# Mixed SSD and attention block followed by a product-key expert layer

A Trainium2 kernel in raw Bass, and a series of changes to it. Each change is traced through the code, then its result is given.

The kernel mixes 512 tokens through an SSD branch, a stick-breaking attention and a memory attention, adds the residual, and then applies a product-key expert layer. Weight blocks stream through an eight-slot ring, and the PSUM banks are shared by numbered jobs with full and free semaphores. For the first 128 tokens the gpsimd queue gathers the chosen expert rows into `urow` slots, and the vector engine takes their dot products. For the other 384 tokens all experts are computed densely with operands split into high and low parts, and the gates are scattered into `gates_d`, a DRAM scratch that sync zeroes first. Each engine runs its own queue, and explicit semaphore counts order the queues against each other.

## The inputs

The reference program's inputs, by name, type and shape:

~~~text
x: float32 [1, 512, 1024]
mem: float32 [1, 256, 1024]
norm1_g: float32 [1, 1024]
w_in: float32 [1, 1024, 2438]
conv_w: float32 [1, 4, 640]
conv_b: float32 [1, 640]
dt_bias: float32 [1, 6]
a_log: float32 [1, 6]
d_skip: float32 [1, 6]
ssd_norm_g: float32 [1, 384]
sb_out_g: float32 [1, 384]
mem_norm_g: float32 [1, 1024]
w_mem_kv: float32 [1, 1024, 512]
mq_norm_g: float32 [1, 64]
mk_norm_g: float32 [1, 64]
mem_out_g: float32 [1, 256]
w_out: float32 [1, 1024, 1024]
norm2_g: float32 [1, 1024]
peer_wq: float32 [1, 1024, 1024]
peer_keys: float32 [1, 8, 2, 128, 64]
peer_u: float32 [1, 16384, 1024]
peer_v: float32 [1, 16384, 1024]
~~~

## The kernel

This version passes the check below. Parts that the changes do not touch are left out, as marked.

~~~python
from contextlib import ExitStack
import numpy as np
import concourse.bass as bass
from concourse import mybir
F32 = mybir.dt.float32
F32R = mybir.dt.float32r
U32 = mybir.dt.uint32
ALU = mybir.AluOpType
ACT = mybir.ActivationFunctionType
AX = mybir.AxisListType
P = 128
D = 1024
DC = D // P
T = 512
NT = T // P
M = 256
MT = M // P
HD = 64
SSD_H, SSD_G, CONV = 6, 2, 4
HPG = SSD_H // SSD_G
SSD_W = SSD_H * HD
CONV_CH = SSD_W + 2 * SSD_G * HD
SC, CC = SSD_W // P, CONV_CH // P
SB_H, SB_W = 6, 384
MEM_H, MEM_W = 4, 256
EPS = 1e-6
PH = 8
NK = 128
TOPK = 16
HK = PH * TOPK
NE = NK * NK
TG = P
TD = T - TG
DT = TD // P
NEG = -3.0e38
CHUNKS = ([("xbc", SSD_W + P * i) for i in range(CC)]
          + [("q", SSD_W + CONV_CH + SSD_H + P * i) for i in range(3)]
          + [("k", SSD_W + CONV_CH + SSD_H + SB_W + P * i) for i in range(3)]
          + [("v", SSD_W + CONV_CH + SSD_H + 2 * SB_W + P * i) for i in range(3)]
          + [("z", P * i) for i in range(3)]
          + [("qm", SSD_W + CONV_CH + SSD_H + 3 * SB_W + P * i) for i in range(2)]
          + [("mk", P * i) for i in range(2)] + [("mv", MEM_W + P * i) for i in range(2)])
CHUNK_OF = {}
for _n, (_kind, _) in enumerate(CHUNKS):
    CHUNK_OF.setdefault(_kind, _n)
LAST_USE = [{"v": f"v{NT - 1}", "mv": f"mv{MT - 1}"}.get(kind, f"{kind}{n - CHUNK_OF[kind]}")
            for n, (kind, _) in enumerate(CHUNKS)]
DT_COL = SSD_W + CONV_CH
SPLIT = [n for n, (kind, _) in enumerate(CHUNKS) if n >= 2 and kind in ("xbc", "q", "k", "z", "qm")]
RING = 8
R_SCORES = [0, 2, 9, None]
PASSES = NK // 4
UR = 8
LOWERED = [8, 28, 28, 28]
DOTTED = [0, 16, 14, 14]
TICKS = 40
SOFT_TICK = 33
AHEAD = 2
def lowered_at(t, tick):
    first = 20 if t == 0 else 0
    return sum(LOWERED[:t]) + LOWERED[t] * min(max(tick - first, 0), TICKS - first) // (TICKS - first)
SOFT_AT = [lowered_at(t, SOFT_TICK) + 1 for t in range(NT)]
LAST_U = [0, 4, 8, 14, 20, PASSES]
ZERO_AT = list(range(RING, RING + 16, 2))
SB_AT = (0, 512, 1024, 896)
SB_N = 1280
STEPS = [("ssd", 0, 0), ("mem", 0, 0), ("mem", 0, 1), ("ssd", 0, 1), ("mem", 0, 2), ("mem", 0, 3), ("mem", 0, 4),
         ("ssd", 0, 2), ("mem", 1, 0), ("mem", 1, 1), ("ssd", 0, 3), ("mem", 1, 2), ("mem", 1, 3), ("mem", 1, 4)]
def turned_at(t):
    return [t - 2] if 2 <= t < NT else [NT - 2, NT - 1] if t == NT else []
def step_jobs(kind, c, t):
    if kind == "ssd":
        return [f"{a}{t}" for a in ("tr", "cb", "dec", "segA", "segB", "ea", "st")
                if not (a == "ea" and t == 0) and not (a == "st" and t == NT - 1)]
    return ([f"sc{c}{t}"] if t < NT else []) + [f"pT{c}{u}" for u in turned_at(t)] + ([f"ym{c}"] if t == NT else [])
JOBS = (["xbc0", "xbc1", "ssqx", "xbc2", "rowx", "xbc3", "xbc4", "dt"] + [f"q{i}" for i in range(3)]
        + [f"k{i}" for i in range(3)] + [f"v{i}" for i in range(NT)] + [f"z{i}" for i in range(3)]
        + [f"qm{i}" for i in range(2)] + ["ssqm", "mk0", "mk1", "rowm", "mv0", "mv1", "mkss0", "mkss1", "qmss"]
        + [name for kind, c, t in STEPS for name in step_jobs(kind, c, t)]
        + ["y0", "y1", "y2", "ssqy", "ssqym"])
JOB = {name: n for n, name in enumerate(JOBS)}
def trunk(nc, xT_d, x_d, memT_d, wch_d, wdt_d, par_d, dtb_d, alog_d, g2row_d, wout_d, wq_d, keys_d,
          uT_d, u_d, v_d, out_d):
    gates_d = nc.dram_tensor("gates_scratch", [NK, P, TD], F32).ap()
    acts_d = nc.dram_tensor("acts_scratch", [NK, P, TD], F32).ap()
    x1_d = nc.dram_tensor("x1_scratch", [P, NT, D], F32).ap()
    ctx = ExitStack()
    with ctx:
        def sem(name):
            return ctx.enter_context(nc.semaphore(name))
        def sb(name, shape, dt=F32, where=ctx):
            return where.enter_context(nc.sbuf_tensor(name, shape, dt))
        psum = ctx.enter_context(nc.psum_tensor("psum", [P, 8, 512], F32))
        ident, ones = sb("ident", [P, P]), sb("ones", [P, P])
        rowid = sb("rowid", [P, DT])
        iota16 = sb("iota16", [P, TOPK])
        eps = sb("eps", [P, 2])
        par = sb("par", [P, 64])
        rowr2, rq = sb("rowr2", [P, NT]), sb("rq", [P, 16])
        mstat = sb("mstat", [P, 4, 2 * NT, 2])
        h2T = sb("h2T", [P, DC, T])
        wring = sb("wring", [P, RING, DC, P])
        eidx = sb("eidx", [P, HK], U32)
        gate0 = sb("gate0", [P, HK])
        blocks_hi = ExitStack()
        bhi = sb("bhi", [P, 2, DC, P], F32R, where=blocks_hi)
        blocks_hi.close()
        h2row = sb("h2row", [P, 2, D])
        xT = h2T
        g1p, gmp = par[:, 0:8], par[:, 8:16]
        convw, convb = par[:, 16:36], par[:, 36:41]
        dskip, ssdg, sbg = par[:, 41:44], par[:, 44:47], par[:, 47:50]
        memg, mqg, mkg = par[:, 50:52], par[:, 52:53], par[:, 53:54]
        first = ExitStack()
        xparts = ExitStack()
        xhi = sb("xhi", [P, DC, T], F32R, where=xparts)
        xparts.close()
        x1 = sb("x1", [P, NT, D], where=first)
        upto = sb("upto", [P, P], where=first)
        after = sb("after", [P, P], where=first)
        from_on = sb("from_on", [P, P], where=first)
        halves = sb("halves", [P, P], where=first)
        one = ExitStack()
        xg = sb("xg", [P, DC, T], where=one)
        ymix = xg
        qT, kT = sb("qT", [P, 3, T], where=one), sb("kT", [P, 3, T], where=one)
        vrow = sb("vrow", [P, NT, SB_W], where=one)
        wdt = sb("wdt", [P, DC, SSD_H], where=one)
        dtb, alog = sb("dtb", [P, SSD_H], where=one), sb("alog", [P, SSD_H], where=one)
        rsB = sb("rsB", [P, T], where=one)
        rowr = sb("rowr", [P, 16], where=one)
        onea = ExitStack()
        memT = sb("memT", [P, DC, M], where=onea)
        rmB = sb("rmB", [P, M], where=onea)
        zT = sb("zT", [P, SC, T], where=onea)
        cin = sb("cin", [P, CC, T + CONV - 1], where=onea)
        xcT = sb("xcT", [P, CC, T], where=onea)
        sq = sb("sq", [P, 2, T], where=onea)
        qmT, qsq = sb("qmT", [P, 2, T], where=onea), sb("qsq", [P, 2, T], where=onea)
        mkT, mksq = sb("mkT", [P, 2, M], where=onea), sb("mksq", [P, 2, M], where=onea)
        mvrow = sb("mvrow", [P, MT, MEM_W], where=onea)
        dts = sb("dts", [P, 5, NT, SSD_H], where=onea)
        gk = sb("gk", [P, 1], where=onea)
        lower = ExitStack()
        xlo, blo = sb("xlo", [P, DC, T], F32R, where=lower), sb("blo", [P, 2, DC, P], F32R, where=lower)
        lower.close()
        xn = sb("xn", [P, NT, 4 * P], where=onea)
        dec, wdd = sb("dec", [P, NT, 12], where=onea), sb("wdd", [P, SSD_H], where=onea)
        sega = sb("sega", [P, 2, SSD_H, P], where=onea)
        adtb = sb("adtb", [P, 2, SSD_H, HD], where=onea)
        cbm = sb("cbm", [P, SSD_G, P], where=onea)
        xdd = sb("xdd", [P, SSD_H, HD], where=onea)
        cdec = sb("cdec", [P, NT, HPG, P], where=onea)
        state = sb("state", [P, NT, HPG, HD], where=onea)
        yg = sb("yg", [P, SC, T], where=onea)
        zeros = yg[:, 0, 0:TD]
        pr = sb("pr", [P, 3, 2, M], where=onea)
        pT = h2row[:].rearrange("p a (b n) -> p a b n", b=2)
        lm = x1[:, 0:3, :].rearrange("p a b -> p (a b)").rearrange("p (t h l) -> p t h l", t=NT, h=SSD_H)
        onea.close()
        oneb = ExitStack()
# ... lines 162 to 173 left out
        uhi, ulo = sb("uhi", [P, 4, DC, P], F32R), sb("ulo", [P, 4, DC, P], F32R)
        hhi, hlo = sb("hhi", [P, DC, TD], F32R), sb("hlo", [P, DC, TD], F32R)
        uraw = h2T[:].rearrange("p c t -> p (c t)").rearrange("p (s c e) -> p s c e", s=4, c=DC)
        sidx = sb("sidx", [P, DT, HK], U32)
        sgate = sb("sgate", [P, DT, HK])
        dots, wrow = sb("dots", [P, HK]), sb("wrow", [P, HK])
        urow = [wring[:, k].rearrange("p c n -> p (c n)") for k in range(UR)]
        act_s = sb("act_s", [P, 4, TD])
        zr = sb("zr", [P, 512], F32R)
        two = ExitStack()
# ... lines 184 to 202 left out
        vhi, vlo = sb("vhi", [P, 4, D], F32R), sb("vlo", [P, 4, D], F32R)
        aring, gring = sb("aring", [P, 4, TD]), sb("gring", [P, 4, TD])
        wf = sb("wf", [P, 2, TD])
        whi, wlo = sb("whi", [P, 4, TD], F32R), sb("wlo", [P, 4, TD], F32R)
        acc0 = sb("acc0", [P, D])
        x1b = h2T[:].rearrange("p c t -> p (c t)").rearrange("p (t d) -> p t d", d=D)
        class Signals(dict):
            def __missing__(self, name):
                self[name] = sem(name)
                return self[name]
# ... lines 213 to 223 left out
        def bank(name):
            return psum[:, JOB[name] % 8, :]
        def full(eng, name):
            eng.wait_ge(job_full[JOB[name] % 8], JOB[name] // 8 + 1)
        def free(ins, name):
            ins.then_inc(job_free[JOB[name] % 8], 1)
        def chain(eng, sm_):
            n = [0]
            def link(ins):
                ins.then_inc(sm_, 1)
                n[0] += 1
                eng.wait_ge(sm_, n[0])
            return link
        def freed(eng, name):
            eng.wait_ge(job_free[JOB[name] % 8], JOB[name] // 8 + 1)
        block = ctx.enter_context(nc.Block())
        @block.sync
        def _(sp):
            sp.dma_start(par[:], par_d).then_inc(s["par_in"], 16)
            sp.dma_start(xT[:, 0:2, :], xT_d[:, 0:2, :]).then_inc(s["xT_in0"], 16)
            sp.dma_start(wring[:, 0, :, :], wch_d[0]).then_inc(w_in[0], 16)
            sp.dma_start(xT[:, 2:8, :], xT_d[:, 2:8, :]).then_inc(s["xT_in1"], 16)
            for n in range(1, len(CHUNKS)):
                if n >= RING:
                    full(sp, LAST_USE[n - RING])
                sp.dma_start(wring[:, n % RING, :, :], wch_d[n]).then_inc(w_in[n % RING], 16)
                if n == 1:
                    sp.dma_start(wdt[:], wdt_d).then_inc(s["wdt_in"], 16)
                    sp.dma_start(dtb[:], dtb_d).then_inc(s["wdt_in"], 16)
                    sp.dma_start(alog[:], alog_d).then_inc(s["wdt_in"], 16)
                if n == 5:
                    sp.dma_start(memT[:], memT_d).then_inc(s["memT_in"], 16)
                if n == RING:
                    sp.wait_ge(s["consts"], 1)
                if n in ZERO_AT:
                    rows = NK * P // (P * len(ZERO_AT))
                    sp.dma_start(gates_d.rearrange("(p i) j t -> p (i j) t", p=P)[:, rows * ZERO_AT.index(n):rows * (ZERO_AT.index(n) + 1), :],
                                 zeros.unsqueeze(1).broadcast_to([P, rows, TD])).then_inc(s["gates_zero"], 16)
            for n in range(len(CHUNKS) - RING, len(CHUNKS)):
                full(sp, LAST_USE[n])
            sp.dma_start(wring[:].rearrange("p a b c -> p (a b c)").rearrange("p (c n) -> p c n", c=DC),
                         wq_d.rearrange("(c p) n -> p c n", p=P)).then_inc(s["wq_in"], 16)
            sp.wait_ge(s["ymix_ready"], 5)
            sp.dma_start(wout[:], wout_d.rearrange("(c p) n -> p c n", p=P)).then_inc(s["wout_in"], 16)
            sp.dma_start(x1[:], x_d.rearrange("(t p) d -> p t d", p=P)).then_inc(s["x_in"], 16)
            sp.dma_start(g2row[:], g2row_d).then_inc(s["g2_in"], 16)
            sp.wait_ge(s["h2row_ready"], NT)
            sp.dma_start(keysT[:], keys_d).then_inc(s["keys_in"], 16)
            sp.dma_start(x1_d, x1[:]).then_inc(s["x1_stored"], 16)
            for k in range(4):
                sp.sem_inc(act_stored[k], 16)
            sp.wait_ge(s["pq_full"], 2)
            sp.wait_ge(s["hlo_ready"], 1)
            def load_u(k, i):
                sp.dma_start(uraw[:, k], uT_d[i]).then_inc(u_in[k], 16)
            def store_act(k, i):
                sp.wait_ge(s["act_ready"], i + 3)
                sp.dma_start(acts_d[i], act_s[:, k, :]).then_inc(act_stored[k], 16)
            def pass_u(q):
                for k in range(4):
                    if not (isinstance(q, int) and q == PASSES - 1):
                        sp.wait_ge(s["u_split"], 4 * q + (k + 1))
                        sp.sem_inc(s["slot_go"], 1)
                        load_u(k, 4 * q + (k + 4))
                    if not (isinstance(q, int) and q == 0 and k == 0):
                        store_act((k - 1) % 4, 4 * q + (k - 1))
            def load_v(k, i):
                sp.dma_start(vraw[:, k, :], v_d[i]).then_inc(v_in[k], 16)
            def load_w(k, i):
                sp.dma_start(gring[:, k, :], gates_d[i]).then_inc(g_in[k], 16)
                sp.dma_start(aring[:, k, :], acts_d[i]).then_inc(a_in[k], 16)
            for k in range(4):
                load_u(k, k)
            pass_u(0)
            a = (sum(LOWERED) + 8) // 4
            with sp.Fori(1, a) as q:
                pass_u(q)
            sp.wait_ge(s["routed_ready"], NT)
            for k in range(4):
                load_v(k, k)
            with sp.Fori(a, PASSES - 2) as q:
# ... lines 305 to 331 left out
        def _(pool):
            link = chain(pool, s["pchain"])
            g = nc.gpsimd
            link(g.memset(zeros, 0.0))
            link(g.memset(ones[:], 1.0))
            link(g.memset(eps[:, 0:1], EPS))
# ... lines 338 to 382 left out
                                        pattern=[[1, P]], channel_multiplier=-1).then_inc(s["nkm_ready"], 1)
                if h:
                    pool.wait_ge(s["sb_w"], h)
                    for a in diag:
                        v_ = wt[:, (h - 1) % 2, a:a + P]
                        g.affine_select(out=v_, in_=v_, compare_op=ALU.is_gt, fill=0.0, base=0,
                                        pattern=[[1, P]], channel_multiplier=-1).then_inc(s["sb_wm"], 1)
            def gather(table, n, used, at):
                k = n % UR
                if n >= UR:
                    pool.wait_ge(row_in[k], 16 * (n // UR))
                    pool.wait_ge(s[used], at)
                g.indirect_dma_start(urow[k], None, table, bass.IndirectOffsetOnAxis(eidx[:, n % HK:n % HK + 1], 0)).then_inc(row_in[k], 16)
            gathered = [0]
            def gather_u(upto_):
                while gathered[0] < min(upto_, HK):
                    gather(u_d, gathered[0], "dot_ready", gathered[0] - UR + 1)
                    gathered[0] += 1
            flat = gates_d.rearrange("i j (t o) -> (i j t) o", o=1)
            def add_gates(tt, h):
                if h:
                    pool.wait_ge(added[tt][(h - 1) % 2], 16 * TOPK * ((h - 1) // 2 + 1))
                for k in range(TOPK * h, TOPK * (h + 1)):
                    g.indirect_dma_start(flat, bass.IndirectOffsetOnAxis(sidx[:, tt, k:k + 1], 0), sgate[:, tt, k:k + 1], None,
                                         compute_op=ALU.add).then_inc(added[tt][h % 2], 16)
            pool.wait_ge(s["eidx_ready"], 1)
            pool.wait_ge(s["gates_zero"], 16 * len(ZERO_AT))
            gather_u(UR + DOTTED[1] - 2)
            for t in range(1, NT):
                pool.wait_ge(s["routed_ready"], t + 1)
                n = gathered[0]
                for h in range(PH):
                    add_gates(t - 1, h)
                    if t < NT - 1:
                        gather_u(n + DOTTED[t + 1] * (h + 1) // PH)
                    else:
                        gather_u(n + 4 * (h + 1))
            gather_u(HK)
            v_rows = v_d.rearrange("i e d -> (i e) d")
            for j in range(UR):
                k = j % UR
                pool.wait_ge(row_in[k], 16 * (HK // UR + j // UR))
                pool.wait_ge(s["dot_ready"], HK - UR + j + 1)
                g.indirect_dma_start(urow[k], None, v_rows, bass.IndirectOffsetOnAxis(eidx[:, j:j + 1], 0)).then_inc(row_in[k], 16)
            for j in range(UR, HK):
                gather(v_rows, HK + j, "vrow_free", j - UR + 5)
        @block.tensor
        def _(pe):
            def mm(out, lhsT, rhs, start=True, stop=True):
                return nc.tensor.matmul(out, lhsT, rhs, start=start, stop=stop)
            def job(name):
                n = JOB[name]
                if n >= 8:
                    pe.wait_ge(job_free[n % 8], n // 8)
                return bank(name)
            other_rows = chain(pe, s["rows_done"])
            def done(ins, name):
                ins.then_inc(job_full[JOB[name] % 8], 1)
            def chunk(n):
                pe.wait_ge(w_in[n % RING], 16 * (n // RING + 1))
                return wring[:, n % RING, :, :]
            def squares(name, ready, width):
                o = job(name)
                for c in range(DC):
                    pe.wait_ge(s[ready], c + 1)
                    last = mm(o[:, 0:width], ones[:], sq[:, c % 2, 0:width], c == 0, c == DC - 1)
                    if c < DC - 1:
                        last.then_inc(s["sq_used"], 1)
                    else:
                        done(last, name)
            def to_rows(name, all_name, scales, tiles):
                o = job(name)
                freed(pe, all_name)
                for t in range(tiles):
                    last = mm(o[:, t:t + 1], scales[0:1, t * P:(t + 1) * P], ones[0:1, 0:1])
                done(last, name)
# ... lines 459 to 477 left out
            def tokens(name, t, n, count, lhs):
                o = job(name)
                for i in range(count):
                    chunk(n + i)
                a = n % RING
                for c in range(DC):
                    last = mm(o[:, 0:count * P], lhs[:, c, t * P:(t + 1) * P], wring[:, a:a + count, c, :],
                              c == 0, c == DC - 1)
                done(last, name)
# ... lines 487 to 624 left out
            for b in range(8):
                pe.wait_ge(job_free[b], len([n for n in range(len(JOBS)) if n % 8 == b]))
            zb = psum[:, 0:3, :].rearrange("p b n -> p (b n)")
            sbk = psum[:, 3:6, :].rearrange("p b n -> p (b n)")
            def scores(h):
                if h:
                    pe.wait_ge(s["z_read"], h)
                e, c = h % 2, h // 2
                for j in range(NT):
                    last = mm(zb[:, SB_AT[j]:SB_AT[j] + T - j * P], kT[HD * e:HD * (e + 1), c, j * P:(j + 1) * P],
                              qT[HD * e:HD * (e + 1), c, j * P:T])
                last.then_inc(s["z_full"], 1)
            def kept(h):
                pe.wait_ge(s["nkm_ready"], 4 * (h + 1))
                if h:
                    pe.wait_ge(s["arg_ready"], h)
                for j in range(NT):
                    for i in range(j, NT):
                        last = mm(sbk[:, SB_AT[j] + (i - j) * P:SB_AT[j] + T - j * P],
                                  (from_on if i == j else ones)[:], nk[:, h % 2, SB_AT[i]:SB_AT[i] + T - i * P],
                                  i == j, i == NT - 1)
                last.then_inc(s["kept_full"], 1)
            def values(h):
                pe.wait_ge(s["sb_wm"], 4 * (h + 1))
                e, c = h % 2, h // 2
                if c == 2 and e == 0:
                    pe.wait_ge(s["ysb_ready"], 1)
                for j in range(NT):
                    last = mm(psum[HD * e:HD * (e + 1), 6 + c % 2, j * P:T], vrow[:, j, HD * h:HD * (h + 1)],
                              wt[:, h % 2, SB_AT[j]:SB_AT[j] + T - j * P], j == 0, j == NT - 1)
                last.then_inc(s["av_full"], 1)
# ... lines 656 to 662 left out
            def project(n, channels_):
                t, half = divmod(n, 2)
                for c in channels_:
                    last = mm(psum[:, 1 + n % 4, :], ymix[:, c, t * P:(t + 1) * P],
                              wout[:, c, half * 512:(half + 1) * 512], c == 0, c == 5)
                return last
# ... lines 669 to 725 left out
            def up(k, i):
                pe.wait_ge(s["uhi_ready"], i + 1)
                pe.wait_ge(s["act_ready"], i + 1)
                out = psum[:, k % 2, 0:TD]
                for c in range(DC):
                    mm(out, uhi[:, k, c, :], hhi[:, c, :], c == 0, False)
                    mm(out, uhi[:, k, c, :], hlo[:, c, :], False, False)
                pe.wait_ge(s["u_split"], i + 1)
                for c in range(DC):
                    last = mm(out, ulo[:, k, c, :], hhi[:, c, :], False, c == DC - 1)
                last.then_inc(s["p1_done"], 1)
            def ups(a, b):
                if a == b:
                    return
                with pe.Fori(a, b) as q:
                    for k in range(4):
                        up(k, 4 * q + k)
            pe.sem_inc(s["p1_done"], 4)
            key_scores(0)
            pe.wait_ge(s["hlo_ready"], 1)
            for h in range(PH):
                pe.wait_ge(s["wqhi_ready"], h + 1)
                if h < 4:
                    pe.wait_ge(s["sco_ready"], h + 1)
                if h >= 4:
                    pe.wait_ge(s["pq_ready"], 2 + h - 3)
                out = psum[:, 4 + h % 4, 0:TD]
                for c in range(DC):
                    mm(out, wqhi[:, h % 2, c, :], hhi[:, c, :], c == 0, False)
                    mm(out, wqhi[:, h % 2, c, :], hlo[:, c, :], False, False)
                pe.wait_ge(s["wqlo_ready"], h + 1)
                for c in range(DC):
                    last = mm(out, wqlo[:, h % 2, c, :], hhi[:, c, :], False, c == DC - 1)
                last.then_inc(s["pq_full"], 1)
            pe.wait_ge(s["pq_ready"], PH + 2)
            a = 0
            for t in range(1, NT):
                ups(a, R_SCORES[t - 1])
                key_scores(t)
                a = R_SCORES[t - 1]
            ups(a, PASSES - 1)
            pe.wait_ge(s["sco_ready"], 4 * NT)
            pe.wait_ge(s["zero_ready"], 1)
            for b in range(2, 8):
                mm(psum[:, b, :], zr[:, 0:P], zr[:])
            pe.sem_inc(s["p2_done"], 4)
            def down(k, i):
                pe.wait_ge(s["v_split"], i + 1)
                pe.wait_ge(s["w_ready"], i + 5)
                for t in range(DT):
                    for l_, r_ in ((whi, vhi), (whi, vlo), (wlo, vhi)):
                        for half in range(2):
                            last = nc.tensor.matmul(psum[:, 2 + 2 * t + half, :], l_[:, k, t * P:(t + 1) * P],
                                                    r_[:, k, half * 512:(half + 1) * 512], start=False, stop=True,
                                                    skip_group_check=True)
                last.then_inc(s["p2_done"], 1)
            for n, (a, b) in enumerate(zip(LAST_U, LAST_U[1:])):
                if n < 4:
                    up(n, NK - 4 + n)
                with pe.Fori(a, b) as q:
                    for k in range(4):
                        down(k, 4 * q + k)
        @block.scalar
        def _(act):
            a_ = nc.scalar.activation
            link = chain(act, s["achain"])
            def exp_ln_tables():
                act.preload_act_table_set("natural_log_exp_and_others")
            exp_ln_tables()
            for c in range(DC):
                act.wait_ge(s["xg_ready"], c + 1)
                a_(xhi[:, c, :], xg[:, c, :], ACT.Copy).then_inc(s["xhi_ready"], 1)
            for c in range(DC):
                act.wait_ge(s["xT_in0" if c < 2 else "xT_in1"], 16)
                if c >= 2:
                    act.wait_ge(s["sq_used"], c - 1)
                a_(sq[:, c % 2, :], xT[:, c, :], ACT.Square).then_inc(s["sqx_ready"], 1)
            act.wait_ge(s["consts"], 1)
            full(act, "ssqx")
# ... lines 805 to 864 left out
            def turned(n):
                c, t = divmod(n, NT)
                full(act, f"pT{c}{t}")
                if n == NT:
                    full(act, "ym0")
                free(a_(pT[:, :, :, t * P:(t + 1) * P], bank(f"pT{c}{t}").rearrange("p (e m l) -> p e m l", e=2, m=2),
                        ACT.Copy), f"pT{c}{t}")
# ... lines 872 to 910 left out
            def front(h):
                k = h % 2
                act.wait_ge(s["z_full"], h + 1)
                if h >= 2:
                    act.wait_ge(s["arg_ready"], h - 1)
                a_(zs[:, k, :], zb, ACT.Copy, scale=HD ** -0.5).then_inc(s["zs_ready"], 1)
                ins = a_(lk[:, k, :], zb, ACT.Abs, scale=HD ** -0.5)
                ins.then_inc(s["z_read"], 1)
                act.wait_ge(s["z_read"], h + 1)
                link(a_(lk[:, k, :], lk[:, k, :], ACT.Exp, scale=-1.0))
                a_(lk[:, k, :], lk[:, k, :], ACT.Ln, bias=1.0).then_inc(s["lk_ready"], 1)
# ... lines 922 to 933 left out
            def turned_rows(n):
                t, half = divmod(n, 2)
                act.wait_ge(s["h2t_full"], n + 1)
                a_(h2T[:, 4 * half:4 * half + 4, t * P:(t + 1) * P],
                   psum[:, 5 + half, :].rearrange("p (c l) -> p c l", c=4), ACT.Copy).then_inc(s["h2T_ready"], 1)
            for t in range(NT):
                act.wait_ge(s["x1_ready"], 2 * t + 2)
                if t >= 2:
                    act.wait_ge(s["h2t_full"], 2 * t)
                link(a_(h2row[:, min(t, 1), :], x1[:, t, :], ACT.Square, accum_out=rowr2[:, t:t + 1]))
                link(a_(rowr2[:, t:t + 1], rowr2[:, t:t + 1], ACT.Ln, scale=1.0 / D, bias=eps[:, 0:1]))
                a_(rowr2[:, t:t + 1], rowr2[:, t:t + 1], ACT.Exp, scale=-0.5).then_inc(s["r2_ready"], 1)
# ... lines 946 to 959 left out
            def upper_wq(h):
                if h >= 2:
                    act.wait_ge(s["pq_full"], h + 1)
                a_(wqhi[:, h % 2], wq[:, :, h * P:(h + 1) * P], ACT.Copy).then_inc(s["wqhi_ready"], 1)
# ... lines 964 to 966 left out
            def key_scores(t, i):
                n = 4 * t + i
                act.wait_ge(s["sco_full"], n + 1)
                if t >= 2:
                    act.wait_ge(s["sco_used"], n - 7)
                a_(sco[:, t % 2, 2 * i:2 * i + 2, :, :], psum[:, 4 + i, :].rearrange("p (h c n) -> p h c n", h=2, c=2),
                   ACT.Copy).then_inc(s["sco_ready"], 1)
            def softmax(t):
                act.wait_ge(s["soft_in"], t + 1)
                a_(sm[:, 1], sm[:, 0], ACT.Exp).then_inc(s["soft_out"], 1)
                act.preload_act_table(ACT.Gelu)
            def upper_u(i):
                act.wait_ge(u_in[i % 4], 16 * (i // 4) + 16)
                act.wait_ge(s["p1_done"], i + 1)
                a_(uhi[:, i % 4], uraw[:, i % 4], ACT.Copy).then_inc(s["uhi_ready"], 1)
            def activations(i):
                act.wait_ge(s["p1_done"], i + 5)
                act.wait_ge(act_stored[i % 4], 16 * (i // 4) + 16)
                a_(act_s[:, i % 4, :], psum[:, i % 2, 0:TD], ACT.Gelu).then_inc(s["act_ready"], 1)
            def tile(i):
                if i + AHEAD < NK:
                    upper_u(i + AHEAD)
                if i:
                    activations(i - 1)
# ... lines 991 to 993 left out
            for h in range(PH):
                act.wait_ge(s["pq_full"], h + 3)
                a_(pqT[:, h, P:T], psum[:, 4 + h % 4, 0:TD], ACT.Copy).then_inc(s["pq_ready"], 1)
                if h < PH - 2:
                    upper_wq(h + 2)
# ... lines 999 to 1010 left out
            def upper_v(k, q):
                act.wait_ge(v_in[k], 16 * q + 16)
                act.wait_ge(s["p2_done"], 4 * q + (k + 1))
                a_(vhi[:, k, :], vraw[:, k, :], ACT.Copy).then_inc(s["vhi_ready"], 1)
            def upper_w(k, q):
                act.wait_ge(s["wf_ready"], 4 * q + (k + 1))
                a_(whi[:, k, :], wf[:, k % 2, :], ACT.Copy).then_inc(s["whi_ready"], 1)
# ... lines 1018 to 1024 left out
        def _(dve):
            v = nc.vector
            count = [0]
            def link(*several):
                for ins in several:
                    ins.then_inc(s["dchain"], 1)
                    count[0] += 1
                dve.wait_ge(s["dchain"], count[0])
# ... lines 1033 to 1118 left out
            def normalized(n):
                c, t = divmod(n, NT)
                freed(dve, f"sc{c}{t}")
                link(v.reciprocal(mstat[:, 3, n, :], mstat[:, 2, n, :]))
                for e in range(2):
                    ins = v.tensor_scalar(pr[:, n % 3, e, :], pr[:, n % 3, e, :], mstat[:, 3, n, e:e + 1], None, ALU.mult)
                ins.then_inc(s["pn_ready"], 1)
# ... lines 1126 to 1138 left out
            for kind, c, t in STEPS:
                if kind == "ssd":
                    ssd(t)
                else:
                    memory(c, t)
            dve.wait_ge(s["gates_zero"], 16 * len(ZERO_AT))
            for i in range(SC):
                full(dve, f"y{i}")
# ... lines 1147 to 1162 left out
            def not_kept(h):
                dve.wait_ge(s["zs_ready"], h + 1)
                dve.wait_ge(s["lk_ready"], h + 1)
                if h >= 2:
                    dve.wait_ge(s["kept_full"], h - 1)
                v.scalar_tensor_tensor(nk[:, h % 2, :], zs[:, h % 2, :], 0.0, lk[:, h % 2, :], ALU.max,
                                       ALU.add).then_inc(s["nk_ready"], 1)
            def head_pair(c):
                dve.wait_ge(s["av_full"], 2 * c + 2)
                v.tensor_copy(ysb[:, c, :], psum[:, 6 + c % 2, :]).then_inc(s["ysb_ready"], 1)
# ... lines 1173 to 1189 left out
            for t in range(NT + 1):
                if t < NT:
                    for half in range(2):
                        n = 2 * t + half
                        dve.wait_ge(s["o_full"], n + 1)
                        cols = slice(half * 512, (half + 1) * 512)
                        v.tensor_tensor(x1[:, t, cols], psum[:, 1 + n % 4, :], x1[:, t, cols], ALU.add).then_inc(s["x1_ready"], 1)
                if t:
                    dve.wait_ge(s["r2_ready"], t)
                    v.scalar_tensor_tensor(h2row[:, min(t - 1, 1), :], x1[:, t - 1, :], rowr2[:, t - 1:t], g2row[:], ALU.mult,
                                           ALU.mult).then_inc(s["h2row_ready"], 1)
            dve.wait_ge(s["hhi_ready"], 1)
            v.tensor_tensor(hlo[:], h2T[:, :, TG:T], hhi[:].bitcast(F32), ALU.subtract).then_inc(s["hlo_ready"], 1)
            wq = wring[:].rearrange("p a b c -> p (a b c)").rearrange("p (c n) -> p c n", c=DC)
            def lower_wq(h):
                dve.wait_ge(s["wqhi_ready"], h + 1)
                v.tensor_tensor(wqlo[:, h % 2], wq[:, :, h * P:(h + 1) * P], wqhi[:, h % 2].bitcast(F32),
                                ALU.subtract).then_inc(s["wqlo_ready"], 1)
            def lower_u(k, i):
                dve.wait_ge(s["uhi_ready"], i + 1)
                v.tensor_tensor(ulo[:, k], uraw[:, k], uhi[:, k].bitcast(F32), ALU.subtract).then_inc(s["u_split"], 1)
            def dot(j):
                k = j % UR
                dve.wait_ge(row_in[k], 16 * (j // UR + 1))
                v.scalar_tensor_tensor(urow[k], urow[k], 1.0, h2row[:, 0, :], ALU.mult, ALU.mult,
                                       accum_out=dots[:, j:j + 1]).then_inc(s["dot_ready"], 1)
            lowered, dotted, at = [0], [0], [0]
            def up_to(blocks, rows):
                while lowered[0] < blocks or dotted[0] < rows:
                    if lowered[0] < blocks:
                        lower_u(lowered[0] % 4, lowered[0])
                        lowered[0] += 1
                    if dotted[0] < rows:
                        dot(dotted[0])
                        dotted[0] += 1
            def between(t):
                at[0] += 1
                if t == 0:
                    if at[0] <= 16:
                        if at[0] % 2:
                            lower_wq(at[0] // 2)
                        return
                    up_to(lowered_at(0, at[0]), 0)
                else:
                    up_to(lowered_at(t, at[0]), sum(DOTTED[:t]) + DOTTED[t] * min(at[0], TICKS) // TICKS)
            def top16(t, pairs):
                link(*[v.max(val[:, 0:8], row) for row, val, at_ in pairs])
# ... lines 1237 to 1245 left out
            def route(t):
# ... lines 1247 to 1266 left out
                for c in range(2):
                    link(v.tensor_tensor(pick[:], posf[:, c].unsqueeze(3).broadcast_to([P, PH, TOPK, TOPK]),
                                         iota16[:].unsqueeze(1).unsqueeze(1).broadcast_to([P, PH, TOPK, TOPK]), ALU.is_equal))
                    between(t)
                    link(v.tensor_tensor(pick[:], pick[:], itopf[:, :, c, :].unsqueeze(2).broadcast_to([P, PH, TOPK, TOPK]),
                                         ALU.mult))
                    between(t)
                    link(v.tensor_reduce(routed[:, c, :].rearrange("p (h k) -> p h k", h=PH), pick[:], AX.X, ALU.add))
                    between(t)
                dve.wait_ge(s["soft_out"], t + 1)
                link(v.tensor_reduce(sm[:, 2, :, 0:1].rearrange("p h o -> p (h o)"), sm[:, 1], AX.X, ALU.add))
                link(v.reciprocal(sm[:, 3, :, 0:1], sm[:, 2, :, 0:1]))
                gate_ = gate0[:] if t == 0 else sgate[:, t - 1]
                link(v.tensor_tensor(gate_.rearrange("p (h k) -> p h k", h=PH), sm[:, 1],
                                     sm[:, 3, :, 0:1].broadcast_to([P, PH, TOPK]), ALU.mult),
                     v.scalar_tensor_tensor(routed[:, 0, :], routed[:, 0, :], float(NK), routed[:, 1, :], ALU.mult, ALU.add))
                if t == 0:
                    link(v.tensor_copy(eidx[:], routed[:, 0, :]))
                    dve.sem_inc(s["eidx_ready"], 1)
                else:
                    link(v.tensor_scalar(sidx[:, t - 1], routed[:, 0, :], float(TD), rowid[:, t - 1:t], ALU.mult, ALU.add))
                dve.sem_inc(s["routed_ready"], 1)
                up_to(sum(LOWERED[:t + 1]), sum(DOTTED[:t + 1]))
            for t in range(NT):
                route(t)
            v.memset(zr[:].bitcast(F32), 0.0).then_inc(s["zero_ready"], 1)
            while lowered[0] < NK - 4:
                left = NK - 4 - lowered[0]
                up_to(lowered[0] + 1, dotted[0] + -(-(HK - dotted[0]) // left))
            dve.sem_inc(s["w_ready"], 4)
            v.memset(acc0[:], 0.0).then_inc(s["vrow_free"], 4)
            dve.wait_ge(s["ge_ready"], 1)
            link(v.tensor_tensor(wrow[:], wrow[:], gate0[:], ALU.mult))
            def weights(k, i, turn):
                dve.wait_ge(a_in[k], 16 * turn)
                dve.wait_ge(g_in[k], 16 * turn)
                dve.wait_ge(s["w_ready"], i + 3)
                v.tensor_tensor(wf[:, k % 2, :], aring[:, k, :], gring[:, k, :], ALU.mult).then_inc(s["wf_ready"], 1)
            def down(q):
                for r in range(UR):
                    k, i = r % 4, UR * q + r
                    if not (isinstance(q, int) and i == NK - 1):
                        weights((k + 1) % 4, i + 1, 2 * q + (r + 1) // 4 + 1)
                    dve.wait_ge(s["vhi_ready"], i + 1)
                    v.tensor_tensor(vlo[:, k, :], vraw[:, k, :], vhi[:, k, :].bitcast(F32), ALU.subtract).then_inc(s["v_split"], 1)
                    dve.wait_ge(s["whi_ready"], i + 1)
                    v.tensor_tensor(wlo[:, k, :], wf[:, k % 2, :], whi[:, k, :].bitcast(F32), ALU.subtract).then_inc(s["w_ready"], 1)
                    dve.wait_ge(row_in[r], 16 * q + 16 * (HK // UR + 1))
                    dve.wait_ge(s["vrow_free"], i + 4)
                    v.scalar_tensor_tensor(acc0[:], urow[r], wrow[:, bass.ds(i, 1)], acc0[:], ALU.mult,
                                           ALU.add).then_inc(s["vrow_free"], 1)
            weights(0, 0, 1)
            for n, (a, b) in enumerate(zip(LAST_U, LAST_U[1:])):
                if n < 4:
                    lower_u(n, NK - 4 + n)
                with dve.Fori(a // 2, min(b, PASSES - 2) // 2) as q:
                    down(q)
            down(PASSES // 2 - 1)
            dve.wait_ge(s["vrow_free"], NK + 4)
            dve.wait_ge(s["x1b_in"], 16)
            v.tensor_tensor(x1b[:, 0, :], x1b[:, 0, :], acc0[:], ALU.add).then_inc(s["final_ready"], 1)
            dve.wait_ge(s["p2_done"], NK + 4)
            for t in range(1, NT):
                for half in range(2):
                    cols = slice(half * 512, (half + 1) * 512)
                    ins = v.tensor_tensor(x1b[:, t, cols], psum[:, 2 * t + half, :], x1b[:, t, cols], ALU.add)
                ins.then_inc(s["final_ready"], 1)
_NAMES = ["xT", "x", "memT", "chunks", "wdt", "par", "dtb", "alog", "g2row", "wout", "wq", "keys", "uT", "u", "v"]
def kernel(x, mem, norm1_g, w_in, conv_w, conv_b, dt_bias, a_log, d_skip, ssd_norm_g, sb_out_g, mem_norm_g,
           w_mem_kv, mq_norm_g, mk_norm_g, mem_out_g, w_out, norm2_g, peer_wq, peer_keys, peer_u, peer_v):
    import concourse.bacc as bacc
    from concourse.bass_utils import run_bass_kernel_spmd
    def blocks(a):
        return a.reshape(DC, P, -1).transpose(1, 0, 2)
    def by_channel(a):
        return a.reshape(-1, P).T
    f = lambda a: np.asarray(a)[0]
    win, wkv = f(w_in), f(w_mem_kv)
    pad = np.zeros((P, 64 - 54), np.float32)
    data = {
        "xT": blocks(f(x).T), "x": f(x), "memT": blocks(f(mem).T),
        "chunks": np.stack([blocks((wkv if kind in ("mk", "mv") else win)[:, a:a + P]) for kind, a in CHUNKS]),
        "wdt": blocks(win[:, DT_COL:DT_COL + SSD_H]),
        "par": np.concatenate([
# ... lines 1351 to 1353 left out
            by_channel(f(mem_out_g)), by_channel(np.tile(f(mq_norm_g), 2)), by_channel(np.tile(f(mk_norm_g), 2)), pad], axis=1),
# ... lines 1355 to 1362 left out
    for name in _NAMES:
        a = np.ascontiguousarray(data[name])
        arrays[f"in_{name}"] = a
        args.append(nc.dram_tensor(f"in_{name}", a.shape, mybir.dt.from_np(a.dtype), kind="ExternalInput").ap())
    args.append(nc.dram_tensor("out_0", (T, D), F32, kind="ExternalOutput").ap())
# ... lines 1368 to 1371 left out
~~~

## The check

Each version is built for the chip and then run in the instruction-level simulator with its race detector on. The run must end, and the outputs must be finite and agree with the reference within bounds. A version can fail by a data race (a PSUM bank conflict among them), a semaphore race, a deadlock, NaN or inf, wrong values, a read of memory that it has not written, or a refusal by the build. The simulator fills memory that was never written with NaN and refuses most reads of bytes that still belong to an earlier tile.

## Change 1, to the kernel above

~~~diff
--- before.py
+++ after.py
@@ -765,7 +765,6 @@
                 a = R_SCORES[t - 1]
             ups(a, PASSES - 1)
             pe.wait_ge(s["sco_ready"], 4 * NT)
-            pe.wait_ge(s["zero_ready"], 1)
             for b in range(2, 8):
                 mm(psum[:, b, :], zr[:, 0:P], zr[:])
             pe.sem_inc(s["p2_done"], 4)
~~~

The change removes the tensor engine's wait on zero_ready before the matmuls that read zr and write PSUM banks 2 to 7. Two things are to be checked: whether the memset of zr has completed before those matmuls read it, given the u_split waits inside ups(a, PASSES - 1), and whether every earlier read of banks 2 to 7 has finished before those matmuls write them.

`zr` is written by `v.memset(zr[:].bitcast(F32), 0.0)`, behind the four `route(t)` calls. Those leave `lowered` at 8 + 28 + 28 + 28 = 92, so blocks 92 to 123 are lowered after the memset, each adding one to `u_split`. R_SCORES makes the last loop `ups(9, 31)`, whose final `up` has i = 123 and waits for `u_split` at 124, the increment of block 123. The Trainium skill's PSUM page calls the Vector queue a strict FIFO, and its VectorE page says one intervening instruction removes a stale tail. Here 31 subtractions intervene. The tensor queue meets that wait before the `zr` matmuls, so they read zeros.

Banks 4 to 7 are last read by the scalar copies of the key scores, and `sco_ready` at 16 is still awaited. `project` used banks 1 to 4. The Vector adds that read them stand ahead of the `hlo_ready` instruction, which the tensor queue awaited, and ahead of block 123. The Gelu reads only banks 0 and 1. Both orders hold, and `u_split` at 124 comes from later on the Vector queue than the memset, so it orders every read that `zero_ready` ordered.

Verdict: it passes the check.

Result: the version passed the check.

## Change 2, to the kernel above

~~~diff
--- before.py
+++ after.py
@@ -52,7 +52,7 @@
 PASSES = NK // 4
 UR = 8
 LOWERED = [8, 28, 28, 28]
-DOTTED = [0, 16, 14, 14]
+DOTTED = [0, 14, 14, 14]
 TICKS = 40
 SOFT_TICK = 33
 AHEAD = 2
@@ -265,6 +265,7 @@
                          wq_d.rearrange("(c p) n -> p c n", p=P)).then_inc(s["wq_in"], 16)
             sp.wait_ge(s["ymix_ready"], 5)
             sp.dma_start(wout[:], wout_d.rearrange("(c p) n -> p c n", p=P)).then_inc(s["wout_in"], 16)
+            sp.wait_ge(s["gates_zero"], 16 * len(ZERO_AT))
             sp.dma_start(x1[:], x_d.rearrange("(t p) d -> p t d", p=P)).then_inc(s["x_in"], 16)
             sp.dma_start(g2row[:], g2row_d).then_inc(s["g2_in"], 16)
             sp.wait_ge(s["h2row_ready"], NT)
@@ -416,7 +417,7 @@
                     if t < NT - 1:
                         gather_u(n + DOTTED[t + 1] * (h + 1) // PH)
                     else:
-                        gather_u(n + 4 * (h + 1))
+                        gather_u(n + 3 * (h + 1))
             gather_u(HK)
             v_rows = v_d.rearrange("i e d -> (i e) d")
             for j in range(UR):
~~~

The change lowers DOTTED[1] to 14, paces the last gather_u steps by 3 rows instead of 4, and makes sync wait on gates_zero before loading x1. Two things are to be checked: whether every dot_ready count that gather awaits is reachable from the rows already gathered, and whether gates_zero reaches 16 * len(ZERO_AT) without depending on anything sync issues after that wait.

With DOTTED[1] at 14, `gather_u(UR + DOTTED[1] - 2)` asks for 20 rows, the next two turns reach 34 and 48, and the last reaches 48 + 3 * 8 = 72 before `gather_u(HK)`. Row n waits for `dot_ready` at n - 7, so row 19 asks for 12, row 33 for 26 and row 47 for 40. Vector's dots end `route(1)`, `route(2)` and `route(3)` at 14, 28 and 42. The rows for them are requested before gpsimd waits for the `routed_ready` that the same route gives. After `route(3)` the closing loop takes the dots to 128, each needing its own row, so every awaited count is reachable.

`gates_zero` is raised by DMAs in sync's own chunk loop. CHUNKS has 23 entries and ZERO_AT holds the even numbers 8 to 22, so all eight DMAs are issued before the new wait, and 8 * 16 = 128 is the count asked. They read `zeros` and write `gates_d`, and use neither `x1` nor `g2row`. The count arrives and sync goes on.

Verdict: it passes the check.

Result: the version passed the check.

## Change 3, on top of change 2

~~~diff
--- before.py
+++ after.py
@@ -265,7 +265,6 @@
                          wq_d.rearrange("(c p) n -> p c n", p=P)).then_inc(s["wq_in"], 16)
             sp.wait_ge(s["ymix_ready"], 5)
             sp.dma_start(wout[:], wout_d.rearrange("(c p) n -> p c n", p=P)).then_inc(s["wout_in"], 16)
-            sp.wait_ge(s["gates_zero"], 16 * len(ZERO_AT))
             sp.dma_start(x1[:], x_d.rearrange("(t p) d -> p t d", p=P)).then_inc(s["x_in"], 16)
             sp.dma_start(g2row[:], g2row_d).then_inc(s["g2_in"], 16)
             sp.wait_ge(s["h2row_ready"], NT)
~~~

The change removes sync's wait on gates_zero between the loads of wout and x1. Two things are to be checked: whether the memory that zeros names stays unwritten until the last DMA into gates_d has read it, and whether add_gates accumulates into gates_d only after every zeroing DMA has landed there.

`zeros` is `yg[:, 0, 0:TD]`. The printed Vector code runs `dve.wait_ge(s["gates_zero"], 16 * len(ZERO_AT))` after STEPS and before `full(dve, f"y{i}")`, so Vector's work on y0 to y2 starts no earlier than the count of 8 * 16 = 128. Sync's next load after the deleted line writes `x1`, allocated in `first`, which is still open when `yg` is allocated in `onea`; the two share no bytes. The load of `wout` stood ahead of the deleted line, so that line never guarded it. Sync's `sp.wait_ge(s["ymix_ready"], 5)` still precedes all of these loads, and the kernel above, which passes, has the same loads in the same order without the deleted line. The source of the zeroing DMAs therefore stays as gpsimd set it.

`add_gates` runs on the gpsimd queue, which has its own `pool.wait_ge(s["gates_zero"], 16 * len(ZERO_AT))` ahead of the first `gather_u` and of the whole loop over t. Eight DMAs add 16 each, so 128 is the sum of all of them and no subset can supply it. Every zeroed row has landed before the first accumulating scatter is issued, with or without sync's wait.

Verdict: it passes the check.

Result: the version passed the check.

## Change 4, on top of change 3

~~~diff
--- before.py
+++ after.py
@@ -1300,7 +1300,7 @@
             def weights(k, i, turn):
                 dve.wait_ge(a_in[k], 16 * turn)
                 dve.wait_ge(g_in[k], 16 * turn)
-                dve.wait_ge(s["w_ready"], i + 3)
+                dve.wait_ge(s["w_ready"], i + 1)
                 v.tensor_tensor(wf[:, k % 2, :], aring[:, k, :], gring[:, k, :], ALU.mult).then_inc(s["wf_ready"], 1)
             def down(q):
                 for r in range(UR):
~~~

The change lowers the w_ready count that weights awaits before writing wf from i + 3 to i + 1. Two things are to be checked: whether the wlo subtraction that last read the same wf slot is ordered before the new product overwrites it, and whether the scalar engine's copy of that slot into whi has finished by then.

`wf` has two slots, chosen by `k % 2`, so the product for block 2 goes into slot 0, which held block 0. In the first trip of `down` the Vector queue holds `weights` for block 1, the `vlo` and `wlo` subtractions of block 0, the `acc0` accumulation, and then `weights` with i = 2. `dve.sem_inc(s["w_ready"], 4)` has put the count at 4, and the `wlo` subtraction of block 0, which reads slot 0, brings it to 5. The new wait asks for 2 + 1 = 3, which the initial 4 already meets. `a_in` and `g_in` count loads, and `vrow_free` at 4 comes from the memset of `acc0`. No awaited count reports the subtraction, so the product is written over a read still open: a data race on `wf`.

The scalar copy into `whi` is covered: the subtraction waits for `whi_ready` at 1, ahead of the product on the same queue.

On a chip the strict FIFO, with the `acc0` instruction between, would let the subtraction consume slot 0 first; the rule broken is the race detector's.

Verdict: it fails with a data race.

Result: the version failed with a data race.

~~~text
RaceCondition: Single-core race (core 0)
WRITE(wf) without proper synchronization with prior op READ(wf) which is DVE instruction #1032, but this WRITE is only synchronized with DVE instructions through #1028.
Prior Instruction I-9055 : DVE TensorTensor wait:S[whi_ready]>=R[DVE_tmp_9050] out=[dt.float32r@wlo_set:[[1536, 128], [1, 384]]] in=[dt.float32@wf_set:[[768, 128], [1, 384]], dt.float32@whi_set:[[1536, 128], [1, 384]]] op=AluOpType.subtract  update:S[w_ready]++1
Current Instruction I-9074 : DVE TensorTensor wait:S[w_ready]>=R[DVE_tmp_9071] out=[dt.float32@wf_set:[[768, 128], [1, 384]]] in=[dt.float32@aring_set+768:[[1536, 128], [1, 384]], dt.float32@gring_set+768:[[1536, 128], [1, 384]]] op=AluOpType.mult  update:S[wf_ready]++1
~~~

## Change 5, to the kernel above

~~~diff
--- before.py
+++ after.py
@@ -416,7 +416,7 @@
                     if t < NT - 1:
                         gather_u(n + DOTTED[t + 1] * (h + 1) // PH)
                     else:
-                        gather_u(n + 4 * (h + 1))
+                        gather_u(n + 3 * (h + 1))
             gather_u(HK)
             v_rows = v_d.rearrange("i e d -> (i e) d")
             for j in range(UR):
~~~

The change makes the gpsimd queue request 3 rather than 4 further rows per add_gates step in the last turn of its loop. Two things are to be checked: whether dot and gather can each always reach the row_in and dot_ready counts the other awaits, and whether gather_u(HK) issues every remaining row once, in order, before the v_rows gathers begin.

Row n waits for `dot_ready` at n - 7, the dot eight rows back in its slot, and `dot(j)` waits for `row_in` of row j. Ahead of the last turn gpsimd requests 8 + 16 - 2 = 22 rows, then 36, then 50. Vector's dots end `route(1)`, `route(2)` and `route(3)` at 16, 30 and 44, so each route finds its rows requested before gpsimd waits for that route's `routed_ready`. Rows 21, 35 and 49 ask for 14, 28 and 42, all inside those totals. In the last turn the requests grow 53, 56, up to 74. Row 73 asks for 66, and Vector is then in its closing loop, which issues dots up to 128. Neither side waits for a count behind its partner's wait.

`gathered[0]` rises by one per `gather`, so `gather_u(HK)` continues at row 74 and ends at 127, each row once. Each slot has then taken 128 / 8 = 16 rows. The first `v_rows` gather into slot k waits for `row_in[k]` at 16 * 16 and for `dot_ready` at 121 + k, which is the last dot in that slot.

Verdict: it passes the check.

Result: the version passed the check.
